# A change to a kernel

A Trainium2 kernel in raw Bass. Each change is traced through the code before it is run; then its result is given, and at the end why.

## The inputs

From the reference program:

~~~python
D_MODEL = 1024
BATCH = 1
SEQ = 256
DEPTH = 2
PLE_DIM = 256
N_NORMS = 6
EPS = 1e-6
D_RNN = 1024
N_RNN_BLOCKS = 16
RNN_BLOCK = D_RNN // N_RNN_BLOCKS
CONV_WIDTH = 4
LRU_C = 8.0
N_DIFF_HEADS = 8
DIFF_HEAD_DIM = 64
DIFF_V_DIM = 2 * DIFF_HEAD_DIM
D_QK = N_DIFF_HEADS * 2 * DIFF_HEAD_DIM
D_ATTN = N_DIFF_HEADS * DIFF_V_DIM
ROPE_THETA = 10000.0
Q_BLOCK = 128
D_FF = 3584
N_EXPERTS = 8
TOP_K = 2
N_DENSE_LAYERS = (DEPTH + 1) // 2
N_MOE_LAYERS = DEPTH // 2
D_IN = 2 * D_RNN + 2 * D_QK + D_ATTN + 2 * D_MODEL
SPLIT_POINTS = (D_RNN, 2 * D_RNN, 2 * D_RNN + D_QK, 2 * D_RNN + 2 * D_QK,
                2 * D_RNN + 2 * D_QK + D_ATTN, 2 * D_RNN + 2 * D_QK + D_ATTN + D_MODEL)
kernel_name = 'hybrid_rglru_diffattn_moe_block'
~~~

The reference program's inputs, by name, type and shape:

~~~text
x: float32 [1, 256, 1024]
p: float32 [2, 1, 256, 256]
positions: int32 [1, 256]
norm_g: float32 [2, 6, 1024]
w_in: float32 [2, 1024, 7168]
conv_w: float32 [2, 4, 1024]
conv_b: float32 [2, 1024]
lru_wa: float32 [2, 16, 64, 64]
lru_ba: float32 [2, 1024]
lru_wx: float32 [2, 16, 64, 64]
lru_bx: float32 [2, 1024]
lru_lam: float32 [2, 1024]
diff_lambda: float32 [2, 4, 64]
subln_g: float32 [2, 128]
w_proj_a: float32 [2, 1024, 1024]
w_proj_b: float32 [2, 1024, 1024]
w_out: float32 [2, 1024, 1024]
ffn_w_gate: float32 [1, 1024, 3584]
ffn_w_up: float32 [1, 1024, 3584]
ffn_w_down: float32 [1, 3584, 1024]
router_w: float32 [1, 1024, 8]
moe_w_gate: float32 [1, 8, 1024, 3584]
moe_w_up: float32 [1, 8, 1024, 3584]
moe_w_down: float32 [1, 8, 3584, 1024]
ple_w_proj: float32 [2, 256, 1024]
ple_w_gate: float32 [2, 1024, 1024]
~~~

## The kernel

This version passes the check below. Parts that the changes do not touch are left out, as marked.

~~~python
import math
from contextlib import ExitStack
import numpy as np
import concourse.bass as bass
from concourse import mybir
ALU = mybir.AluOpType
ACT = mybir.ActivationFunctionType
AX = mybir.AxisListType
F32 = mybir.dt.float32
F32R = mybir.dt.float32r
I32 = mybir.dt.int32
P = 128
D = 1024
SEQ = 256
DEPTH = 2
KT = D // P
BLK = SEQ // P
# ... lines 18 to 31 left out
RAW = 6
HC = CH // 2
SPL = 3
# ... lines 35 to 38 left out
FFN0 = PP0 + 1
GATE0 = FFN0 + FFN
BASE = (0, GATE0 + 4)
PLEP1 = BASE[1] + MIX
# ... lines 43 to 49 stand in the diff
PAIRED = (7, 8, 15, 16, 23, 24, 27)
TURN_M = (9, 12, 17, 20, 25, 28, 30)
LISTED = 16
LATE = 38
# ... lines 54 to 56 left out
assert FFN % RAW == 0 and FFN % SPL == 0
def bass_hybrid_rglru_diffattn_moe(nc, x, p, positions, norm_g, w_in, conv_w, conv_b, lru_wa, lru_ba, lru_wx,
# ... lines 59 to 62 left out
    with ctx:
        base0 = 16512
        cursor = [base0]
        def at(name, off, shape, dt=F32):
            return nc.alloc_sbuf_tensor_at(name, shape, dt, offset=off)
# ... lines 68 to 73 left out
        first = cursor[0]
        whi = [keep(f"whi{i}", [P, CH], F32R) for i in range(SPL)]
        wlo = [keep(f"wlo{i}", [P, CH], F32R) for i in range(SPL)]
        X = keep("X", [P, BLK, D])
        PF = keep("PF", [P, DEPTH, PKT, SEQ])
        IDENT = keep("IDENT", [P, P])
# ... lines 80 to 87 left out
        V2 = keep("V2", [P, P])
# ... lines 89 to 99 left out
        SM = keep("SM", [P, 144])
# ... lines 101 to 105 left out
        JINFO = keep("JINFO", [P, 5], I32)
        def beside(off, phase):
            return off + (first + phase - off) % LANE
        arena = beside(cursor[0], MOVING)
        KB = 1024
# ... lines 111 to 127 left out
        o_gel = o_rt + 16 * KB
        GEL = at("GEL", o_gel, [P, KT, SEQ])
        U = at("U", o_gel, [P, KT, SEQ])
        SQ = at("SQ", o_gel, [P, KT, SEQ])
        o_q = o_gel + 8 * KB
        Q = at("Q", o_q, [P, KT, SEQ])
        K = at("K", o_q + 8 * KB, [P, KT, SEQ])
        SGB = at("SGB", o_q + 8 * KB, [P, BLK, D])
        V = at("V", o_q + 16 * KB, [P, BLK, D])
        o_sga = o_q + 24 * KB
        SGA = at("SGA", o_sga, [P, BLK, D])
        QT = at("QT", o_sga, [P, 3, 2, SEQ])
        QW = at("QW", o_rin, [P, 4, 2, SEQ])
# ... lines 141 to 144 left out
        OALL = at("OALL", o_q, [P, HEADS, BLK, P])
        TH = K
        SPNEG = SM[:, 72:88]
        HSQ, HSD, HRS = SM[:, 120:136], SM[:, 0:16], SM[:, 16:32]
# ... lines 149 to 153 left out
        PP = (at("PP0", o_sga, [P, BLK, D]), at("PP1", o_q + 16 * KB, [P, BLK, D]))
        PHI = at("PHI", o_rt + 12 * KB, [P, PKT, SEQ], F32R)
        PLO = at("PLO", o_rt + 14 * KB, [P, PKT, SEQ], F32R)
        GROW = (at("GROW0", o_q, [P, D]), at("GROW1", a1 + 56 * KB, [P, D]), at("GROW2", o_q + 8 * KB, [P, D]),
                at("GROW3", o_q, [P, D]), at("GROW4", a0 + 12 * KB, [P, D]), at("GROW5", o_q + 8 * KB, [P, D]))
        ZG = (at("ZG0", o_q + 4 * KB, [P, D]), at("ZG1", a1 + 60 * KB, [P, D]), at("ZG2", o_q + 12 * KB, [P, D]),
              at("ZG3", o_q + 4 * KB, [P, D]), at("ZG4", a0 + 52 * KB, [P, D]), at("ZG5", o_q + 12 * KB, [P, D]))
        ZGB = {2: at("ZGB2", o_q + 16 * KB, [P, D]), 5: at("ZGB5", o_sga, [P, D])}
        SQR = (at("SQR0", o_q + 20 * KB, [P, 256]), at("SQR1", o_sga + 4 * KB, [P, 256]))
        Z = (at("Z0", o_q, [P, BLK, D]), at("Z1", a0 + 16 * KB, [P, BLK, D]))
        HF = at("HF", o_rt, [P, KT, SEQ])
        HROW = at("HROW", o_rt + 8 * KB, [P, D])
        HTOK = at("HTOK", o_gel, [P, BLK, D])
# ... lines 167 to 173 left out
        FACC = at("FACC", o_q, [P, BLK, D])
# ... lines 175 to 180 left out
        S = at("S", o_m + 2 * KB, [P, SEQ])
        JT = at("JT", o_m + 3 * KB, [P, 2 + 2 * BLK, MAX_EXTRA, EXPERTS])
        MA = at("MA", o_q + 8 * KB, [P, 2, 512])
        Y = at("Y", o_m + 4 * KB, [P, D])
        o_l = o_q + 12 * KB
        LIST = at("LIST", o_l, [P, MAX_JOBS + 1, 2])
        NEXT = at("NEXT", o_l + 128, [P, 1], I32)
# ... lines 188 to 190 left out
        RI = at("RI", o_l + 256, [P, 2, BLK, 2], I32)
        SELR = at("SELR", o_l + 896, [P, BLK, EXPERTS], F32R)
        BEFR = at("BEFR", o_l + 1024, [P, P], F32R)
        ONER = at("ONER", o_l + 1536, [P, P], F32R)
        PLACE = at("PLACE", o_l + 512, [P, 5, BLK, EXPERTS])
        assert a1 + 40 * KB <= o_q
        PT = at("PT", o_rt, [P, DEPTH * BLK, PLE])
# ... lines 198 to 207 stand in the diff
            return STAT[:, 4 + 2 * b + h:5 + 2 * b + h]
        def stat(i, b):
            return STAT[:, 8 + 2 * i + b:9 + 2 * i + b]
        BZ, DZ, RZ, BX, DX, RC = range(6)
# ... lines 212 to 216 left out
        B = [ctx.enter_context(nc.psum_tensor(f"bank{i}", [P, 512], F32)) for i in range(8)]
        def sem(name):
            return ctx.enter_context(nc.semaphore(name))
        s_w = [sem(f"s_w{i}") for i in range(RAW)]
        s_hi = sem("s_hi")
        s_lo = sem("s_lo")
        s_pe = sem("s_pe")
# ... lines 224 to 226 left out
        s_ldv = sem("s_ldv")
# ... lines 228 to 232 left out
        s_bdz = sem("s_bdz")
        s_half = sem("s_half")
        s_pool = sem("s_pool")
        s_sgn = sem("s_sgn")
        s_ac = sem("s_ac")
        s_dc = sem("s_dc")
        s_tq = sem("s_tq")
        s_tb = sem("s_tb")
        s_tc = sem("s_tc")
# ... lines 242 to 244 left out
        s_r1 = sem("s_r1")
        s_c0 = sem("s_c0")
        s_c1 = sem("s_c1")
# ... lines 248 to 378 left out
            return 4 * n + order(n, b, h)
        def xcount(n, b, h):
            return 4 * n + 2 * b + h + 1
        def pcount(n, b, h):
# ... lines 383 to 392 stand in the diff
        def rt(n):
            return RT[:, n, :, :]
        def rt1(n):
            return RT[:, n, :, 0:1]
# ... lines 397 to 407 left out
        def _(sp):
            def vectors():
                at_row = 0
                for v in (conv_w.rearrange("l j (t p) -> (l j t) p", p=P),
# ... lines 412 to 414 left out
                    sp.dma_start(R2[at_row:at_row + n, :], v).then_inc(s_ldv, 16)
                    at_row += n
            def load(b, jobs, src, k):
# ... lines 418 to 421 left out
                sp.dma_start(raw[b % RAW][:, :].rearrange("p (k n) -> p k n", k=k), src).then_inc(s_w[b % RAW], 16)
            def mixer(layer):
                b = BASE[layer]
                wi = rows(w_in[layer])
                for c in range(28):
                    if layer == 0 and c == 2:
                        vectors()
                        sp.dma_start(POSI[:, :], positions.partition_broadcast(P)[:, 0, :]).then_inc(s_ld0, 16)
                        sp.dma_start(IFR[:, :], inv_freq).then_inc(s_ld0, 16)
# ... lines 431 to 470 left out
            with sp.Fori(0, 2) as it:
                for s in range(2, 8):
                    for n, w in enumerate((gate, up)):
                        b = FFN0 + 2 * s + n
                        sp.wait_ge(s_lo, 2 * (b - RAW + 1) + 24 * it)
                        sp.dma_start(raw[b % RAW][:, :].rearrange("p (k n) -> p k n", k=8),
                                     w[:, :, bass.ds(it * 1536 + 256 * s, 256)]).then_inc(s_w[b % RAW], 16)
# ... lines 478 to 498 left out
        def _(pool):
            pool.memset(IDENT[:, :], 0.0).then_inc(s_id, 1)
# ... lines 501 to 504 left out
            pool.affine_select(out=IDENT[:, :], in_=IDENT[:, :], compare_op=ALU.not_equal, fill=1.0, base=0,
                               pattern=[[-1, P]], channel_multiplier=1).then_inc(s_id, 1)
            pool.memset(BEFORE[:, :], 1.0).then_inc(s_pool, 1)
            pool.memset(MASK[:, :], 0.0).then_inc(s_pool, 1)
            pool.memset(RIN[:, :, 0:3], 0.0).then_inc(s_pool, 1)
            pool.memset(JR[:, :, EXPERTS:], -1.0).then_inc(s_pool, 1)
# ... lines 511 to 516 left out
            pool.memset(BD[:, :, :, :], 0.0).then_inc(s_bdz, 1)
            pool.iota(IOTA[:, :], [[1, P]], base=0, channel_multiplier=0,
                      allow_small_or_imprecise_dtypes=True).then_inc(s_pool, 1)
            pool.wait_ge(s_pool, 5)
            pool.affine_select(out=BEFORE[:, :], in_=BEFORE[:, :], compare_op=ALU.is_gt, fill=0.0, base=0,
                               pattern=[[1, P]], channel_multiplier=-1).then_inc(s_pool, 1)
            pool.affine_select(out=MASK[:, P:SEQ], in_=MASK[:, P:SEQ], compare_op=ALU.is_ge, fill=NEG, base=0,
                               pattern=[[-1, P]], channel_multiplier=1).then_inc(s_pool, 1)
            angled = [0]
            def angle(ins):
                angled[0] += 1
                ins.then_inc(s_an, 1)
                pool.wait_ge(s_an, angled[0])
            def angles():
                g, magic = nc.gpsimd, 1.5 * 2.0 ** 23
                c1 = 6.28125
                c2 = math.floor((2 * math.pi - c1) * 2.0 ** 20) / 2.0 ** 20
                c3 = 2 * math.pi - c1 - c2
                whole, turned = TT[:, 1, :], TT[:, 0, :]
# ... lines 536 to 543 stand in the diff
                    angle(g.tensor_tensor(turned, turned, TT[:, 2, :], ALU.add))
                angle(g.tensor_scalar(turned, turned, 3.1415925, -3.1415925, ALU.min, ALU.max))
                angle(g.tensor_scalar(TT[:, 2, :], turned, 0.0, 2.0, ALU.is_ge, ALU.mult))
                angle(g.tensor_scalar(TT[:, 2, :], TT[:, 2, :], -1.0, None, ALU.add))
                angle(g.tensor_tensor(TT[:, 2, :], TT[:, 2, :], turned, ALU.mult))
                g.tensor_scalar(whole, TT[:, 2, :], -1.0, math.pi / 2, ALU.mult, ALU.add).then_inc(s_r0, 1)
            def gates(layer):
                for kind, w in enumerate((lru_wa, lru_wx)):
# ... lines 552 to 560 stand in the diff
                    pool.wait_ge(s_eva, eva(layer, 6 + i))
                    if i < 4:
                        pool.wait_ge(s_u, 4 * layer + 4)
                    else:
# ... lines 565 to 586 left out
            pool.wait_ge(s_pe, 2 * (FFN0 + FFN))
            gain_row(GROW[2], 0, 5, s_g)
            pool.wait_ge(s_pe, 2 * (GATE0 + 2))
            pool.memset(BD[:, :, :, :], 0.0).then_inc(s_bdz, 1)
            pool.memset(RIN[:, :, 0:3], 0.0).then_inc(s_bdz, 1)
            pool.wait_ge(s_bdz, 3)
# ... lines 593 to 609 left out
            gates(1)
# ... lines 611 to 636 left out
            def chosen():
# ... lines 638 to 642 left out
                link(folded(rt(W2), SM[:, 50:52].unsqueeze(2)))
                pool.wait_ge(s_rc, 10)
                g.tensor_tensor(SM[:, 50:52], SM[:, 50:52], STAT[:, 8 + 2 * RC:10 + 2 * RC], ALU.mult).then_inc(r_d, 1)
            first, second = PLACE[:, 2], PLACE[:, 3]
# ... lines 647 to 676 left out
            def remainders():
# ... lines 678 to 692 left out
                g.tensor_copy(JINFO[:, 1:4], SM[:, 141:144]).then_inc(r_extra, 1)
# ... lines 694 to 734 left out
        def _(act):
# ... lines 736 to 752 left out
            def hi(b, jobs=0, parts=range(2)):
                act.wait_ge(s_w[b % RAW], 16 * (b // RAW + 1) + 16 * (FFN // RAW) * jobs)
                for e in parts:
                    if not (isinstance(jobs, int) and b + FFN * jobs < SPL):
                        act.wait_ge(s_pe, 2 * (b - SPL) + e + 1 + 2 * FFN * jobs)
                    r = slice(HC * e, HC * e + HC)
                    nc.scalar.activation(whi[b % SPL][:, r], raw[b % RAW][:, r], ACT.Copy).then_inc(s_hi, 1)
# ... lines 760 to 768 left out
            def square_z(n, b, h):
                if n in (0, 3):
                    if b == 0:
                        act.wait_ge(s_z, (1 if n == 0 else 8) + h)
                    else:
                        act.wait_ge(s_pe, 2 * (BASE[n // 3] + 36 + 2 * h + 2))
                    square(B[Z_BANK[b][h]][:, :], ssz(b, h), s_zq)
                elif n == 1:
                    if (b, h) == (1, 1):
                        act.wait_ge(s_pe, 2 * (FFN0 + FFN))
# ... lines 779 to 794 left out
            def square_x(m, b):
                for h in range(2):
                    if m:
                        act.wait_ge(s_xn, xcount(m - 1, b, h))
                    else:
                        act.wait_ge(s_ldx[b], 16)
                    square(X[:, b, half(h)], ssx(b, h), s_xq)
# ... lines 802 to 806 left out
            def gained(m, b, h, dst, s):
# ... lines 808 to 810 left out
                for i in range(4):
                    t = 4 * h + i
                    ins = nc.scalar.activation(dst[:, t, P * b:P * b + P], bank[:, P * i:P * i + P], ACT.Copy,
                                               scale=gcol(layer, n, t))
                ins.then_inc(s, 1)
            def high(m, b, h):
# ... lines 817 to 847 stand in the diff
                                         ACT.Copy).then_inc(s_tc, 1)
            def pair(t, i):
                return t[:, 2 * i:2 * i + 2, :]
            def bank2(n):
# ... lines 852 to 856 left out
            def gate_functions(layer, j):
                for t in (2 * j, 2 * j + 1):
# ... lines 859 to 861 left out
                    link(nc.scalar.activation(T2[:, t, :], bank[:, 0:SEQ], ACT.Sigmoid, bias=V2[:, 80 + col:81 + col]))
                    nc.scalar.activation(IG[:, t, :], bank[:, SEQ:], ACT.Sigmoid, bias=V2[:, 96 + col:97 + col])
# ... lines 864 to 867 left out
            def decays(layer, g):
                for t in range(4 * g, 4 * g + 4):
                    col = layer * KT + t
                    ins = nc.scalar.activation(T2[:, t, :], T2[:, t, :], ACT.Exp, scale=SPNEG[:, col:col + 1])
                ins.then_inc(s_al, 1)
            def evict(layer, c, blk):
                if blk == 0:
                    act.wait_ge(s_b0, first_block(layer, c))
                else:
                    act.wait_ge(s_pe, 2 * (BASE[layer] + c + 1))
                src = straight(B[unit_bank(unit(c, blk))])
                h = column_half(c)
                if c < 16:
                    act.wait_ge(s_rc, 6 * layer + 2)
                    nc.scalar.activation(by_halves(V[:, blk, half(h)]), src, ACT.Copy,
# ... lines 883 to 892 left out
            def merged_high(layer, h, blk):
                act.wait_ge(s_mt, 4 * layer + 2 * h + blk + 1)
                nc.scalar.activation(YAH[:, 4 * h:4 * h + 4, P * blk:P * blk + P],
                                     B[M_BANK[h][blk]][:, :].rearrange("p (t s) -> p t s", t=4), ACT.Copy,
                                     scale=0.5).then_inc(s_mh, 1)
            def mixer(layer):
                b = BASE[layer]
                for c in range(MIX - 4):
                    if c in (1, 15, 21, 23, 25, 27):
                        evict(layer, c, 0)
                    if c < 35:
                        hi(b + c + SPL)
                    h = c - 18
                    if 0 <= h < HEADS:
# ... lines 907 to 910 left out
                        nc.scalar.activation(WT[:, h % 2, :], B[6][:, 0:384], ACT.Copy).then_inc(s_wc, 1)
                    h = c - 19
                    if 0 <= h < HEADS:
# ... lines 914 to 917 left out
                        nc.scalar.activation(OALL[:, h, :, :], B[7][:, 0:SEQ].rearrange("p (a n) -> p a n", a=2),
                                             ACT.Copy)
                        for a in range(BLK):
                            ins = nc.scalar.activation(OSQ[:, h % 2, P * a:P * a + P], B[7][:, P * a:P * a + P],
                                                       ACT.Square, accum_out=HSQ[:, 2 * h + a:2 * h + a + 1])
                        ins.then_inc(s_oc, 1)
# ... lines 924 to 930 stand in the diff
                        n = 8 * layer + i
                        if i >= 3:
                            act.wait_ge(s_qr, n - 2)
                        nc.scalar.activation(by_blocks(QT[:, i % 3, :, :]), in_order(c % 3),
                                             ACT.Copy).then_inc(s_eva, 1)
# ... lines 936 to 938 left out
                    elif c == 25:
                        act.wait_ge(s_y, layer + 1)
                        nc.scalar.activation(YAH[:, :, :], GEL[:, :, :], ACT.Copy).then_inc(s_yh, 1)
# ... lines 942 to 950 left out
                    if 0 <= h < HEADS:
# ... lines 952 to 954 left out
                        for m in range(2):
                            nc.scalar.activation(sc[:, P * m:P * m + P], sc[:, P * m:P * m + P], ACT.Exp,
                                                 bias=AMX[:, q, m:m + 1], scale=HD ** -0.5,
                                                 accum_out=ASUM[:, q, m:m + 1])
                        for m in range(2):
                            r = sc[:, SEQ * (m + 1):SEQ * (m + 2)]
                            ins = nc.scalar.activation(r, r, ACT.Exp, bias=AMX[:, q, 2 + m:3 + m], scale=HD ** -0.5,
# ... lines 962 to 967 left out
                    if c in (29, 30):
                        g = c - 29
                        act.wait_ge(s_ot, 2 * layer + g + 1)
                        for i in (2 * g, 2 * g + 1):
                            ins = nc.scalar.activation(YBH[:, 2 * i:2 * i + 2, :], bank2(4 + i), ACT.Copy,
                                                       scale=GSUB[:, layer:layer + 1])
                        ins.then_inc(s_ybh, 1)
                    if c == 35:
# ... lines 976 to 978 left out
                        hi(b + c + SPL)
                        merged_high(layer, 1, 1)
            def split_p(layer):
                nc.scalar.activation(PHI[:, :, :], PF[:, layer, :, :], ACT.Copy).then_inc(s_ph, 1)
            def embed(layer, b, h):
                if (b, h) == (1, 1):
                    act.wait_ge(s_pe, 2 * ((PP0, PLEP1)[layer] + 1))
                else:
                    act.wait_ge(s_pz, 3 * layer + 2 * b + h + 1)
                nc.scalar.activation(by_halves(PP[layer][:, b, half(h)]), straight(B[PP_BANK[b][h]]),
                                     ACT.Copy).then_inc(s_pp, 1)
            def gate_part(layer, jobs, q):
                if q == 0:
                    act.wait_ge(s_zh, layer + 1)
                else:
                    act.wait_ge(s_pe, 2 * ((MOE0 if layer else GATE0) + 4) + 2 * FFN * jobs)
# ... lines 995 to 997 left out
            def gate(layer, jobs, b, h):
# ... lines 999 to 1001 left out
                else:
                    act.wait_ge(s_pe, 2 * ((MOE0 if layer else GATE0) + 2 * h + 2) + 2 * FFN * jobs)
# ... lines 1004 to 1014 left out
            high(1, 0, 0)
            square_z(0, 1, 1)
            high(1, 0, 1)
            embed(0, 0, 0)
            high(1, 1, 0)
            high(1, 1, 1)
# ... lines 1021 to 1027 left out
            def dense(s, b, it):
                for n in range(2):
                    nb = b + n + SPL
                    act.wait_ge(s_w[nb % RAW], 16 * (nb // RAW + 1) + 32 * it)
                    for e in range(2):
                        act.wait_ge(s_pe, 2 * (b + n) + e + 1 + 24 * it)
                        r = slice(HC * e, HC * e + HC)
                        nc.scalar.activation(whi[nb % SPL][:, r], raw[nb % RAW][:, r], ACT.Copy).then_inc(s_hi, 1)
# ... lines 1036 to 1039 left out
                nc.scalar.activation(FH[:, bass.ds(2 * s, 2), :] if not isinstance(s, int) else pair(FH, s),
                                     FA[:, q, :].rearrange("p (t s) -> p t s", t=2), ACT.Copy).then_inc(f_h, 1)
# ... lines 1042 to 1112 left out
            def first_high(u):
                act.wait_ge(r_t, u + 1)
                nc.scalar.activation(XGH[:, 4 * u:4 * u + 4, :],
                                     B[TURN_BANK[u]][:, :].rearrange("p (t s) -> p t s", t=4),
                                     ACT.Copy).then_inc(m_gh, 1)
# ... lines 1118 to 1123 left out
            nc.scalar.activation(SM[:, 52:54], SM[:, 50:52], ACT.Exp).then_inc(r_e, 1)
# ... lines 1125 to 1128 left out
            def job(j, last):
                nc.scalar.activation(JUNK[:, :], EPSC[:, :], ACT.Silu)
                for c in range(FFN):
                    if c == FFN - 1:
                        act.wait_ge(s_pe, 2 * (MOE0 + FFN) + 2 * FFN * j)
# ... lines 1134 to 1145 left out
                    if c - 1 in TURN_M:
                        f = TURN_M.index(c - 1)
                        act.wait_ge(m_t, 7 * j + f + 1)
                        nc.scalar.activation(ATH[:, 4 * f:4 * f + 4, :], B[6][:, :].rearrange("p (t s) -> p t s", t=4),
                                             ACT.Copy).then_inc(m_th, 1)
                    if c in TURN_X:
                        u = TURN_X.index(c)
                        act.wait_ge(m_g, 2 * j + u + 1)
                        nc.scalar.activation(XGH[:, 4 * u:4 * u + 4, :],
                                             B[7][:, :].rearrange("p (t s) -> p t s", t=4), ACT.Copy).then_inc(m_gh, 1)
# ... lines 1156 to 1190 left out
        def _(dve):
# ... lines 1192 to 1203 left out
            def lo(b, jobs=0):
                for e in range(2):
                    lo_half(b, e, jobs)
# ... lines 1207 to 1216 left out
            def rest(m, b, h):
                layer, n = m // 3, 2 * (m % 3)
                dve.wait_ge(s_hh, hcount(m, b, h))
                bank = B[T_BANK[m][b][h]]
                for i in range(4):
                    t = 4 * h + i
                    ins = v.scalar_tensor_tensor(out=HL[:, t, P * b:P * b + P], in0=bank[:, P * i:P * i + P],
                                                 scalar=gcol(layer, n, t), in1=HH[:, t, P * b:P * b + P].bitcast(F32),
                                                 op0=ALU.mult, op1=ALU.subtract)
                ins.then_inc(s_hl, 1)
# ... lines 1227 to 1255 left out
            def inverse_x(m, b):
                dve.wait_ge(s_xs, 2 * ROOTS.index(m) + b + 1)
                v.reciprocal(stat(RC, b), stat(DX, b)).then_inc(s_rc, 1)
# ... lines 1259 to 1293 left out
            def convolve(layer, j):
                link(scaled(RIN[:, 2 * j:2 * j + 2, 3:], (j + 2) % 3))
                dve.sem_inc(s_evd, 1)
                if j == 0:
                    dve.wait_ge(s_bdz if layer else s_pool, 3 if layer else 7)
# ... lines 1299 to 1330 left out
            def tables_scaled(layer):
                if layer == 0:
                    dve.wait_ge(s_r1, 2)
                v.tensor_tensor(COSR[:, :], COS[:, :], RINV[:, :], ALU.mult)
                link(v.tensor_tensor(SINR[:, :], SIN[:, :], RINV[:, :], ALU.mult))
            def rotate(layer, i):
# ... lines 1337 to 1339 left out
                turned = QW[:, i % 4, :, :]
                dve.wait_ge(s_qs[i % 4], 64 * (2 * layer + i // 4 + 1))
                v.tensor_tensor(turned, turned, sin, ALU.mult)
                link(v.tensor_tensor(dst, QT[:, i % 3, :, :], cos, ALU.mult))
                v.tensor_tensor(dst, dst, turned, ALU.add).then_inc(s_qr, 1)
# ... lines 1345 to 1383 left out
            def constants():
                dve.wait_ge(s_c1, 2)
                for layer in range(DEPTH):
                    init = 0.8 - 0.6 * math.exp(-0.3 * layer)
                    link(v.tensor_tensor(NLAM[:, layer:layer + 1], SM[:, 65 + 2 * layer:66 + 2 * layer],
                                         SM[:, 64 + 2 * layer:65 + 2 * layer], ALU.subtract))
                    v.tensor_scalar(NLAM[:, layer:layer + 1], NLAM[:, layer:layer + 1], -init, None, ALU.add)
                    v.tensor_scalar(GSUB[:, layer:layer + 1], V1[:, 96 + layer:97 + layer], 1.0 - init, None, ALU.mult)
                y, s1, s2, poly = SM[:, 0:16], SM[:, 72:88], SM[:, 88:104], SM[:, 104:120]
                link(v.tensor_scalar(s1, y, 2.0, None, ALU.add))
                link(v.reciprocal(s1, s1))
                link(v.tensor_tensor(s1, s1, y, ALU.mult))
                link(v.tensor_tensor(s2, s1, s1, ALU.mult))
                link(v.tensor_scalar(poly, s2, 1.0 / 17, None, ALU.mult))
                for n in (15, 13, 11, 9, 7, 5, 3):
                    link(v.scalar_tensor_tensor(out=poly, in0=poly, scalar=1.0 / n, in1=s2, op0=ALU.add, op1=ALU.mult))
                link(v.scalar_tensor_tensor(out=poly, in0=poly, scalar=1.0, in1=s1, op0=ALU.add, op1=ALU.mult))
                link(v.scalar_tensor_tensor(out=poly, in0=poly, scalar=2.0, in1=SM[:, 32:48], op0=ALU.mult, op1=ALU.add))
                v.tensor_scalar(SPNEG, poly, -8.0, None, ALU.mult)
                v.tensor_scalar(SPLAM[:, :], poly, 4.0, None, ALU.mult).then_inc(s_c2, 1)
            def gated(layer, c, blk):
# ... lines 1405 to 1408 left out
                else:
                    dve.wait_ge(s_pe, 2 * (BASE[layer] + c + 1))
# ... lines 1411 to 1424 left out
            def mixer(layer):
                b = BASE[layer]
                for c in range(MIX - 4):
                    if c == 8:
                        input_gates(layer)
                    if c in (29, 31, 33, 35):
                        gated(layer, c, 0)
                    if 16 <= c < 24:
# ... lines 1433 to 1448 stand in the diff
                                        ALU.mult).then_inc(s_hrc, 1)
                    if 8 <= c < 16:
                        rotate(layer, c - 8)
                    if 16 <= c < 20:
# ... lines 1453 to 1481 left out
                    if c == 35:
# ... lines 1483 to 1486 left out
                        lo(b + c + SPL)
# ... lines 1488 to 1498 left out
            def embedded_part(layer, q):
# ... lines 1500 to 1508 left out
                    v.tensor_tensor_reduce(SQR[layer][:, :], z, z, 1.0, 0.0, ALU.mult, ALU.add,
                                           LAST[:, 0:1]).then_inc(s_zd, 1)
                    if n == 2:
                        mean_last(n)
# ... lines 1513 to 1528 stand in the diff
            v.scalar_tensor_tensor(out=SM[:, 16:32], in0=lam, scalar=-1.0, in1=lam, op0=ALU.mult, op1=ALU.min)
            v.tensor_scalar(SM[:, 32:48], lam, -1.0, 0.0, ALU.mult, ALU.max)
            dl = DL[:, :, :].rearrange("p (a b) d -> p a b d", b=2)
            link(v.tensor_tensor(TT[:, 3, :].rearrange("p (a d) -> p a d", a=4), dl[:, :, 0, :], dl[:, :, 1, :],
# ... lines 1533 to 1538 stand in the diff
            lo(MIX - 1)
            lo(PP0)
            mean_z(0, 0).then_inc(s_zb, 1)
            gain_z(0, 0, 1)
            add_z(0, 0)
            gain_z(0, 1, 0)
            lo(FFN0)
            rest(1, 0, 0)
# ... lines 1547 to 1549 left out
            rest(1, 0, 1)
            rest(1, 1, 0)
            rest(1, 1, 1)
            lo(FFN0 + 1)
            for b in range(BLK):
                mean_x(1, b)
            lo(FFN0 + 2)
            def dense(s, b, it):
                q = (b - FFN0) // 2 % 2
                fs, fa = (t[:, q, :].rearrange("p (t s) -> p t s", t=2) for t in (FS, FA))
                for n in range(2):
                    nb = b + n + SPL
                    for e in range(2):
                        dve.wait_ge(s_hi, 2 * nb + e + 1 + 24 * it)
                        r = slice(HC * e, HC * e + HC)
                        v.tensor_tensor(wlo[nb % SPL][:, r], raw[nb % RAW][:, r], whi[nb % SPL][:, r].bitcast(F32),
# ... lines 1566 to 1594 left out
            for d in range(12):
                lo(FFN0 + GU + d + SPL)
# ... lines 1597 to 1602 left out
            rest(2, 0, 0)
# ... lines 1604 to 1607 left out
            rest(2, 0, 1)
            lo(GATE0 + 2)
            rest(2, 1, 0)
            rest(2, 1, 1)
            for b in range(BLK):
                bias_x(2, b)
            for b in range(BLK):
                inverse_x(2, b)
            lo(GATE0 + 3)
# ... lines 1617 to 1713 left out
            def job(j, last):
                for c in range(FFN):
# ... lines 1716 to 1721 left out
                    if c in PAIRED:
# ... lines 1723 to 1725 left out
                        dve.wait_ge(s_pe, 2 * (MOE0 + up + 1) + 2 * FFN * j)
# ... lines 1727 to 1792 left out
        def _(pe):
# ... lines 1794 to 1818 left out
            def chunk8(b, x, bank, ready=None, jobs=0, turns=0):
                for k in range(KT):
# ... lines 1821 to 1828 left out
                    if k % 4 == 3:
                        ins.then_inc(s_pe, 1)
            def chunk8_joined(b, banks, it):
                for k in range(KT):
                    if k % 4 == 0:
                        split(b, k // 4, 0, it)
                    for t in range(2):
                        cols = slice(256 * k + P * t, 256 * k + P * t + P)
                        mm(B[banks[t]][:, :], whi[b % SPL][:, cols], HHL[:, :, k, :].rearrange("p h (a n) -> p h n a", a=2),
                           start=k == 0, stop=False, skip_group_check=True)
                        ins = mm(B[banks[t]][:, 0:SEQ], wlo[b % SPL][:, cols], turns(HH[:, k, :]), start=False,
                                 stop=k == KT - 1, skip_group_check=True)
                    if k % 4 == 3:
                        ins.then_inc(s_pe, 1)
            def chunk8_first(b, m, bank, jobs=0):
                out = [B[bank][:, SEQ * t:SEQ * t + SEQ] for t in range(2)]
                for k in range(KT):
# ... lines 1846 to 1849 left out
                    for t in range(2):
                        cols = slice(256 * k + P * t, 256 * k + P * t + P)
                        mm(out[t], whi[b % SPL][:, cols], turns(HH[:, k, :]), start=k == 0 and t == 0, stop=False,
                           skip_group_check=True)
                        mm(out[t], wlo[b % SPL][:, cols], turns(HH[:, k, :]), start=False, stop=False,
                           skip_group_check=True)
                for k in range(KT):
                    if k % 4 == 0:
                        pe.wait_ge(s_hl, hcount(m, 1, k // 4))
                    for t in range(2):
                        cols = slice(256 * k + P * t, 256 * k + P * t + P)
                        ins = mm(out[t], whi[b % SPL][:, cols], turns(HL[:, k, :]), start=False, stop=k == KT - 1,
                                 skip_group_check=True)
                    if k % 4 == 3:
                        ins.then_inc(s_pe, 1)
            def tokens8(b, x, blk, k0, bank, release, ready=None, jobs=0, middle=None):
                for k in range(4):
# ... lines 1867 to 1872 left out
                    if release and k % 2 == 1:
                        ins.then_inc(s_pe, 1)
# ... lines 1875 to 1877 left out
            def tokens8_first(b, m, blk, h, bank, release, jobs, middle=None):
                x = slice(P * blk, P * blk + P)
                pe.wait_ge(s_hh, hcount(m, blk, h))
                for k in range(4):
                    if k % 2 == 0:
                        split(b, k // 2, jobs)
                    mm(B[bank][:, :], HH[:, 4 * h + k, x], turns(whi[b % SPL][:, half(k)]), start=k + h == 0,
                       stop=False, skip_group_check=True)
                    mm(B[bank][:, :], HH[:, 4 * h + k, x], turns(wlo[b % SPL][:, half(k)]), start=False, stop=False,
# ... lines 1887 to 1890 left out
                for k in range(4):
                    ins = mm(B[bank][:, :], HL[:, 4 * h + k, x], turns(whi[b % SPL][:, half(k)]), start=False,
                             stop=h == 1 and k == 3, skip_group_check=True)
                    if release and k % 2 == 1:
                        ins.then_inc(s_pe, 1)
                return ins
            def turn_x(m, b, h, free=None):
                if m:
                    pe.wait_ge(s_xn, xcount(m - 1, b, h))
                else:
                    pe.wait_ge(s_ldx[b], 16)
                if m in (1, 2) and b == 1:
                    pe.wait_ge(s_hl, hcount(m, 0, h))
                if m == 4 and b == 1:
                    pe.wait_ge(s_hf, h + 1)
                for i in range(4):
                    t = 4 * h + i
                    ins = nc.tensor.transpose(B[T_BANK[m][b][h]][:, P * i:P * i + P], X[:, b, P * t:P * t + P],
                                              IDENT[:, :])
                ins.then_inc(s_tp, 1)
# ... lines 1911 to 1913 left out
            def inverse_row(m, bank):
                pe.wait_ge(s_rc, 2 * m + 2)
                for b in range(BLK):
                    ins = nc.tensor.transpose(B[bank][:, P * b:P * b + P], stat(RC, b).to_broadcast([P, P]),
                                              IDENT[:, :])
# ... lines 1919 to 1921 left out
                    mm(B[0][:, 0:P], ONES[:, :], ONES[:, :], start=True, stop=True)
            pe.wait_ge(s_id, 3)
            warm(IDLE[0])
            pe.wait_ge(s_id, 4)
# ... lines 1926 to 1934 stand in the diff
                    r = [slice(P * blk, P * blk + P) for blk in range(BLK)]
                    for blk in range(BLK):
                        pe.wait_ge(s_hh, hcount(0, blk, n))
                        for k in range(4):
                            if k % 2 == 0:
                                split(n, k // 2)
# ... lines 1941 to 1946 stand in the diff
                            ins = mm(B[blk][:, :], HL[:, 4 * n + k, r[blk]], turns(whi[n][:, half(k)]), start=False,
                                     stop=n == 1 and k == 3, skip_group_check=True)
                            if blk == 1 and k % 2 == 1:
# ... lines 1950 to 1959 stand in the diff
                    for k in range(PKT):
                        for b in range(BLK):
                            ins = nc.tensor.transpose(B[4 + layer][:, SEQ * k + P * b:SEQ * k + P * b + P],
                                                      PT[:, BLK * layer + b, P * k:P * k + P], IDENT[:, :])
                    ins.then_inc(s_tq, 1)
# ... lines 1965 to 1990 left out
            def turn(layer, h):
# ... lines 1992 to 1996 left out
                for i, c in enumerate((0, SEQ, SEQ + P)):
                    ins = nc.tensor.transpose(B[6][:, P * i:P * i + P], sc[:, c:c + P], IDENT[:, :])
# ... lines 1999 to 2012 left out
            def turn_heads(layer, g):
                pe.wait_ge(s_yf, 2 * layer + g + 1)
                for i in range(8 * g, 8 * g + 8):
                    ins = nc.tensor.transpose(B[4 + i // 4][:, P * (i % 4):P * (i % 4) + P], OALL[:, i // 2, i % 2, :],
                                              IDENT[:, :])
# ... lines 2018 to 2040 left out
            def values_first():
                b, m = BASE[1], 3
                for blk in range(BLK):
# ... lines 2044 to 2057 left out
                    for n in range(2):
                        pe.wait_ge(s_hl, hcount(m, blk, n))
                        for k in range(4):
                            ins = mm(B[blk][:, :], HL[:, 4 * n + k, x], turns(whi[(b + n) % SPL][:, half(k)]), start=False,
                                     stop=n == 1 and k == 3, skip_group_check=True)
                            if blk == 1 and k % 2 == 1:
                                ins.then_inc(s_pe, 1)
# ... lines 2065 to 2132 left out
            def embed(layer):
                b = (PP0, PLEP1)[layer]
                pe.wait_ge(s_pl, layer + 1)
                for blk in range(BLK):
                    for h in range(2):
                        last = (blk, h) == (1, 1)
                        for k in range(PKT):
# ... lines 2140 to 2143 left out
                            if last:
                                ins.then_inc(s_pe, 1)
# ... lines 2146 to 2155 left out
            def embed_gates(b, jobs, layer):
                m = 3 * layer + 2
                tokens8_first(b, m, 0, 0, PP_BANK[0][0], False, jobs)
                tokens8_first(b + 1, m, 0, 1, PP_BANK[0][0], False, jobs, lambda: turn_x(m, 1, 0)).then_inc(s_z, 1)
# ... lines 2160 to 2164 left out
                for q in range(2):
                    if q:
                        pe.wait_ge(s_pg, 5 * layer + 1)
                    for k in range(KT):
# ... lines 2169 to 2173 left out
                        if q and k % 2 == 1:
                            ins.then_inc(s_pe, 1)
# ... lines 2176 to 2214 left out
            for d in range(12):
                pe.wait_ge(f_l, d + 1)
                for k in range(2):
# ... lines 2218 to 2220 left out
                    ins.then_inc(s_pe, 1)
            pe.wait_ge(f_l, 14)
            for blk in range(BLK):
                for h in range(2):
                    for d in (12, 13):
                        for k in range(2):
                            ins = down(d, k, blk, h)
                            if (blk, h) == (1, 1):
                                ins.then_inc(s_pe, 1)
# ... lines 2230 to 2267 left out
            with pe.Fori(0, jobs) as j:
                for c in range(FFN):
# ... lines 2270 to 2273 left out
                    if c < WIDE:
# ... lines 2275 to 2277 left out
                        for k in range(2):
# ... lines 2279 to 2284 left out
                            ins.then_inc(s_pe, 1)
                    elif c < GU:
# ... lines 2287 to 2290 left out
                        for k in range(4):
# ... lines 2292 to 2296 left out
                            if k % 2 == 1:
                                ins.then_inc(s_pe, 1)
                    else:
# ... lines 2300 to 2304 left out
                        for k in range(2):
# ... lines 2306 to 2310 left out
                            ins.then_inc(s_pe, 1)
# ... lines 2312 to 2364 left out
~~~

## The check

Each version is built for the chip and then run in the instruction-level simulator with its race detector on. The run must end, and the outputs must be finite and agree with the reference within bounds. A version can fail by a data race, a semaphore race, a deadlock, NaN or inf, wrong values, a read of memory that it has not written, or a refusal by the build. The simulator fills memory that was never written with NaN and refuses most reads of bytes that still belong to an earlier tile. The race detector takes semaphore waits and drains, with what follows from them, as order. Queue order serves between TensorE's matmuls and transposes, except in the row-tile case below; on another engine it does not order a compute instruction's write after an earlier compute instruction's read, whatever the distance. It also counts as data races, when nothing orders them, two engines on one PSUM bank and 32-partition quadrant, reads included; two matmuls from different row tiles of one tiling mode into one bank and quadrant; and two Pool instructions in which different Q7 cores both read or both write the same 16 partitions, the cores being counted from each operand's start partition. A wait on an engine's compute instruction covers its earlier compute instructions. Most reads of SBUF or PSUM bytes last written under another tensor's name are refused, padding included.

## Change 1, to the kernel above

~~~diff
--- before.py
+++ after.py
@@ -43,7 +43,7 @@
 MOE0 = PLEP1 + 1
 COLUMNS = (4, 4, 1, 1, 1, 1, 2, 2, 2, 2, 3, 3, 3, 3, 4, 4, 0, 0, 0, 0, 5, 5, 5, 5, 6, 6, 6, 6)
 N_LD0, N_LD1, N_LD2, N_LDV = 2, 2, 2, 5
-IDLE = (12, 12)
+IDLE = (7, 15)
 TURN_X = (32, 34)
 WIDE = 24
 GATED = (3, 4, 11, 12, 19, 20, 25)
@@ -198,10 +198,10 @@
         R1 = at("R1", o_rt + 4 * KB, [98, P])
         R2 = at("R2", o_rt + 5 * KB, [P, P])
         DL = at("DL", o_rt + 6 * KB, [P, DEPTH * 4, HD])
-        POSI = at("POSI", o_gel, [P, SEQ], I32)
-        POSF = at("POSF", o_gel + KB, [P, SEQ])
-        TT = at("TT", o_gel + 2 * KB, [P, 4, SEQ])
-        IFR = at("IFR", o_gel + 6 * KB, [P, 1])
+        POSI = at("POSI", o_q, [P, SEQ], I32)
+        POSF = at("POSF", o_q + KB, [P, SEQ])
+        TT = at("TT", o_q + 2 * KB, [P, 4, SEQ])
+        IFR = at("IFR", o_q + 6 * KB, [P, 1])
         def ssz(b, h):
             return STAT[:, 2 * b + h:2 * b + h + 1]
         def ssx(b, h):
@@ -383,10 +383,12 @@
             return {2: 0, 4: 5, 5: 9}[n] + order(n, b, h)
         def part(q):
             return slice(512 + 256 * q, 768 + 256 * q)
+        def turned(m, b, h):
+            return 2 * b + h + 1 if m else 2 * h + b + 1
         def hcount(m, b, h):
-            return 4 * (m if m < 4 else m - 1) + 2 * b + h + 1
+            return 4 * (m if m < 4 else m - 1) + turned(m, b, h)
         def tcount(m, b, h):
-            return 4 * m + 2 * b + h + 1
+            return 4 * m + turned(m, b, h)
         block = ctx.enter_context(nc.Block())
         ROOTS = (0, 2, 4, 5)
         LG, RANK, O1, O2, W1, W2, RK, CNT, TMP = range(9)
@@ -536,8 +538,7 @@
                 pool.wait_ge(s_ld0, 16 * N_LD0)
                 angle(g.tensor_copy(POSF[:, :], POSI[:, :]))
                 angle(g.tensor_scalar(turned, POSF[:, :], IFR[:, 0:1], None, ALU.mult))
-                angle(g.tensor_scalar(whole, turned, 1.0 / (2 * math.pi), None, ALU.mult))
-                angle(g.tensor_scalar(whole, whole, magic, None, ALU.add))
+                angle(g.tensor_scalar(whole, turned, 1.0 / (2 * math.pi), magic, ALU.mult, ALU.add))
                 angle(g.tensor_scalar(whole, whole, -magic, None, ALU.add))
                 for c in (c1, c2, c3):
                     angle(g.tensor_scalar(TT[:, 2, :], whole, -c, None, ALU.mult))
@@ -552,9 +553,10 @@
                     pairs = w[layer].rearrange("(t h) c d -> h c t d", h=2)
                     for h in range(2):
                         pool.dma_start(BD[HD * h:HD * h + HD, kind, :, HD * h:HD * h + HD], pairs[h]).then_inc(s_bd, 16)
+            pool.wait_ge(s_bdz, 1)
+            pool.wait_ge(s_w[2], 16)
+            gates(0)
             angles()
-            pool.wait_ge(s_bdz, 1)
-            gates(0)
             def exchange(layer):
                 for i in range(8):
                     n = 8 * layer + i
@@ -817,31 +819,31 @@
                 gained(m, b, h, HH, s_hh)
             act.wait_ge(s_id, 3)
             table(ACT.Sqrt)
-            square_x(0, 0)
             act.wait_ge(s_tq, 1)
             nc.scalar.activation(V1[:, :], B[3][:, 0:98], ACT.Copy).then_inc(s_tc, 1)
             act.wait_ge(s_tc, 1)
             high(0, 0, 0)
+            high(0, 1, 0)
             high(0, 0, 1)
             hi(0)
-            high(0, 1, 0)
             high(0, 1, 1)
             hi(1)
+            square_x(0, 0)
+            act.wait_ge(s_tq, 2)
+            nc.scalar.activation(V2[:, :], B[3][:, 128:256], ACT.Copy).then_inc(s_tc, 1)
             square_x(0, 1)
             hi(2)
-            act.wait_ge(s_tq, 2)
-            nc.scalar.activation(V2[:, :], B[3][:, 128:256], ACT.Copy).then_inc(s_tc, 1)
             for b in range(BLK):
                 root_x(0, b)
+            act.wait_ge(s_c0, 1)
+            nc.scalar.activation(SM[:, 0:16], SM[:, 16:32], ACT.Exp).then_inc(s_c1, 1)
+            nc.scalar.activation(SM[:, 64:68], SM[:, 68:72], ACT.Exp).then_inc(s_c1, 1)
             def sines():
                 act.wait_ge(s_r0, 1)
                 act.wait_ge(s_sgn, 4)
                 nc.scalar.activation(SIN[:, :], TT[:, 0, :], ACT.Sin, scale=SGN[:, 0:1]).then_inc(s_r1, 1)
                 nc.scalar.activation(COS[:, :], TT[:, 1, :], ACT.Sin).then_inc(s_r1, 1)
-            def constants():
-                act.wait_ge(s_c0, 1)
-                nc.scalar.activation(SM[:, 0:16], SM[:, 16:32], ACT.Exp).then_inc(s_c1, 1)
-                nc.scalar.activation(SM[:, 64:68], SM[:, 68:72], ACT.Exp).then_inc(s_c1, 1)
+            def turned_p():
                 for n in range(2):
                     act.wait_ge(s_tq, 3 + n)
                     nc.scalar.activation(PF[:, n, :, :], B[4 + n][:, :].rearrange("p (t s) -> p t s", t=2),
@@ -924,7 +926,8 @@
                     if c in (1, 15, 21, 23, 25, 27):
                         evict(layer, c, 1)
                     if c == 1 and layer == 0:
-                        constants()
+                        turned_p()
+                    if c == 3 and layer == 0:
                         sines()
                     if 6 <= c < 14:
                         i = c - 6
@@ -1433,16 +1436,17 @@
                         mask_max(layer, c - 16)
                     if 17 <= c < 25:
                         difference(layer, c - 17)
-                    if c < 35:
+                    first = layer == 0 and 2 <= c < 6
+                    if c < 35 and not first:
                         lo(b + c + SPL)
                     if c == 2:
                         inverse_row(2 * layer + 1, 3)
+                    if first:
+                        dve.wait_ge(s_pe, 2 * (b + c + 1))
                     if 2 <= c < 6:
-                        if c == 2 and layer == 0:
-                            dve.wait_ge(s_r1, 2)
                         convolve(layer, c - 2)
-                    if c == 1 and layer == 0:
-                        constants()
+                    if first:
+                        lo(b + c + SPL)
                     if c == 6:
                         tables_scaled(layer)
                         v.tensor_scalar(HALVED, STAT[:, 8 + 2 * RC:10 + 2 * RC], 0.5, None,
@@ -1513,16 +1517,13 @@
                 last_g[1][1] = mark(v.tensor_tensor(ZGB[n][:, part(q)], z, GROW[n][:, part(q)], ALU.mult))
             dve.wait_ge(s_tc, 1)
             rest(0, 0, 0)
+            rest(0, 1, 0)
+            lo(0)
             rest(0, 0, 1)
-            lo(0)
-            rest(0, 1, 0)
             rest(0, 1, 1)
             lo(1)
             for b in range(BLK):
                 bias_x(0, b)
-            lo(2)
-            for b in range(BLK):
-                inverse_x(0, b)
             dve.wait_ge(s_tc, 2)
             dve.wait_ge(s_ldl, 16)
             lam = V2[:, 112:128]
@@ -1533,6 +1534,10 @@
                                  ALU.mult))
             v.tensor_reduce(SM[:, 68:72], TT[:, 3, :].rearrange("p (a d) -> p a d", a=4), AX.X,
                             ALU.add).then_inc(s_c0, 1)
+            lo(2)
+            for b in range(BLK):
+                inverse_x(0, b)
+            constants()
             mixer(0)
             split_p(0)
             gain_z(0, 0, 0)
@@ -1926,9 +1931,9 @@
             turn_x(0, 0, 0)
             pe.wait_ge(s_ld1, 16 * N_LD1)
             nc.tensor.transpose(B[3][:, 0:98], R1[:, :], IDENT[0:98, 0:98]).then_inc(s_tq, 1)
+            turn_x(0, 1, 0)
             turn_x(0, 0, 1)
-            for h in range(2):
-                turn_x(0, 1, h)
+            turn_x(0, 1, 1)
             warm(IDLE[1])
             def first_chunks():
                 for n in range(2):
@@ -1941,6 +1946,10 @@
                             for w in (whi, wlo):
                                 mm(B[blk][:, :], HH[:, 4 * n + k, r[blk]], turns(w[n][:, half(k)]),
                                    start=n == 0 and k == 0 and w is whi, stop=False, skip_group_check=True)
+                    if n == 0:
+                        pe.wait_ge(s_ldv, 16 * N_LDV)
+                        pe.wait_ge(s_pool, 7)
+                        nc.tensor.transpose(B[3][:, 128:256], R2[:, :], IDENT[:, :]).then_inc(s_tq, 1)
                     for blk in range(BLK):
                         pe.wait_ge(s_hl, hcount(0, blk, n))
                         for k in range(4):
@@ -1950,10 +1959,6 @@
                                 ins.then_inc(s_pe, 1)
                         if blk == 0 and n == 1:
                             ins.then_inc(s_b0, 1)
-                    if n == 0:
-                        pe.wait_ge(s_ldv, 16 * N_LDV)
-                        pe.wait_ge(s_pool, 7)
-                        nc.tensor.transpose(B[3][:, 128:256], R2[:, :], IDENT[:, :]).then_inc(s_tq, 1)
             def turn_p():
                 pe.wait_ge(s_ld2, 16 * N_LD2)
                 for layer in range(DEPTH):
~~~

### Trace

1. The hunks, in order.
 - `IDLE` goes from (12, 12) to (7, 15): the count of warm matmuls into B[0].
 - `POSI`, `POSF`, `TT` and `IFR` move from `o_gel` to `o_q`, with the same shapes.
 - `turned(m, b, h)` is new. It changes `hcount` and `tcount` for m = 0.
 - Pool: two `tensor_scalar` calls are fused. `gates(0)` runs before `angles()`, behind a new wait on `s_w[2]`.
 - ACT start: the order of `high`, `square_x`, the V2 copy and the two Exp calls changes.
 - ACT mixer: `turned_p()` runs at c = 1 and `sines()` at c = 3.
 - DVE mixer: for layer 0 and c = 2..5, `lo` follows `convolve`, with a new `s_pe` wait. The `s_r1` wait is gone.
 - DVE start: the `rest` order changes, the lambda work moves ahead of `lo(2)`, and `constants()` runs before `mixer(0)`.
 - PE: the turn order changes, and the R2 transpose moves into the middle of the n = 0 pass.

2. Counts for m = 0. `2 * h + b + 1` gives (b,h) = (0,0):1, (1,0):2, (0,1):3, (1,1):4. PE issues `turn_x` as (0,0), (1,0), (0,1), (1,1). ACT's `high` and DVE's `rest` use the same order, so `s_tp`, `s_hh` and `s_hl` all match. `first_chunks` waits 1 and 2 at n = 0, then 3 and 4 at n = 1. A wait on (1,0) at 2 still covers both blocks of half 0. For m > 0 the formula is the old one.

3. Does the name `turned` clash? `angles` and `rotate` each assign their own local `turned` and call neither count. `hcount` resolves in the outer function. In DVE's `mixer`, `first` is a local; `beside` reads the outer one. No printed line rebinds either in the outer scope.

4. Memory of the moved tiles. POSI takes o_q+0..1K, POSF 1..2K, TT 2..6K and IFR starts at 6K. Q spans o_q..+8K. K and SGB start at +8K, V at +16K, QT at +24K. GROW0, ZG0, FACC and OALL lie over these bytes but come later: OALL is first written at c = 19. Layer 0's early evictions (c < 16) write V, which is disjoint. Q appears to be written by `rotate`, from c = 8.
 - Is that write after the last TT read? `tables_scaled` at c = 6 does `dve.wait_ge(s_r1, 2)`. `s_r1` comes from the two Sin activations, which follow `act.wait_ge(s_r0, 1)`, the last Pool instruction of `angles`. That chain covers Pool's and ACT's accesses.
 - TT row 3 is read by DVE's own reduce, and queue order does not protect a later write. The reduce raises `s_c0`, ACT waits for it and raises `s_c1`, and `constants` waits `s_c1` at 2. It is ordered.

5. The removed wait. `if c == 2 and layer == 0: dve.wait_ge(s_r1, 2)` kept U (o_gel) off TT. TT no longer lies there, so the hazard is gone. Parts of `convolve` are left out, so any scratch it uses cannot be checked; the printed alias `TH = K` is at +8K, clear of TT.

6. The fused `tensor_scalar`: turned · 1/(2π), then + 1.5·2^23. The result is stored as fp32 before −magic is added in a separate instruction, so it still rounds to an integer. Each step still waits on `s_an`, which settles the Q7 cores.

7. Pool's new order. `s_bdz` at 1 precedes the BD DMAs. `s_w[2]` at 16: load 2 is the first on that semaphore, and load 8 waits for `s_lo` of chunk 2, which follows `hi(2)`, which needs load 2 landed. Only one DMA can therefore meet 16. SP issues load 2 with no wait on Pool in the printed lines, so there is no cycle. `angles` then waits on `s_ld0`, filled by SP at c = 2.

8. R2's transpose into B[3][:, 128:256]. ACT read B[3][:, 0:98] earlier. PE has passed `s_hh` at 1 and 2, and `high(0,0,0)` follows the V1 copy on ACT, so that read is complete.
 - Could bank 3 be one of m = 0's turn banks, read by DVE in `rest`? T_BANK is left out, but R1 is transposed into bank 3 right after the first turn and ACT copies it while later turns run. A turn bank of 3 would already clash in the version before, which passes. The open groups in B[0] and B[1] are untouched by a transpose into bank 3.
 - The next PE write to bank 3, `inverse_row`, waits `s_rc` at 2. That follows `root_x`, issued after the V2 copy on ACT.

9. Start-up cycle check.
 - ACT: V1, `high` (0,0), (1,0), (0,1), `hi(0)`, `high(0,1,1)`, `hi(1)`, `square_x(0,0)`, then a wait on `s_tq` 2. PE needs `s_hh` 2, hi/lo of chunk 0, `s_ldv` and `s_pool` 7. DVE gives `lo(0)` after two rests that need `s_hh` 1 and 2 only. It is met.
 - ACT goes on: V2 (`s_tc` 2), `square_x(0,1)`, `hi(2)`, `root_x` (needs `bias_x`, which DVE issues after `lo(1)`), then waits `s_c0`. DVE passes `bias_x`, `s_tc` 2 and `s_ldl`, and raises `s_c0`. `lo(2)` needs `hi(2)`, and `inverse_x` needs `root_x`; both are ahead on ACT. `constants` needs `s_c1` 2, which ACT raises before `hi(3)`. No cycle.
 - The issue of the DL load behind `s_ldl` is left out. It would matter only if it stood behind a load that needs `lo(2)`; nothing shown says so.

10. DVE mixer, c = 2: the new wait is `s_pe` ≥ 6, chunk 2 complete. That is the value that `hi(5)` waited for (2·(5−3)+1+1 = 6), formerly inherited through `lo(5)`. At c = 5 it is 12, and `hi(8)` gives 12 too. The bank read in `scaled` is thus still behind PE.
 - Can `inverse_row` before `lo(5)` hang? It needs PE's row transposes. Chunk 5 reuses bank 2, which `convolve(0)` frees with `s_evd`, so those transposes have to stand before chunk 5's writes and need no `lo` later than lo(4), from c = 1. It closes. c = 3 and 4 go likewise: chunk c+3 waits for `convolve` and then `lo`, both on DVE in that order.

11. ACT mixer. `turned_p` waits `s_tq` 3 and 4 at the place where `constants` did, so the PE side is unchanged. `sines` at c = 3 precedes DVE's c = 6 wait. Reaching c = 3 needs `hi(6)`, i.e. chunk 3, which needs lo(3). Nothing there depends on `s_r1`.

12. Constants moved early: SM[:, 0:16] is written by Exp after `s_c0`; V1 and V2 are covered by `s_tc` 1 and 2. HSD reuses SM 0:16 only at the heads.

13. Weighing. No printed line leads to a fault. The riskiest new access is Q written over TT, closed by `dve.wait_ge(s_r1, 2)` in `tables_scaled`. The remaining doubt is in left-out lines: scratch in `convolve`, and where DL is loaded. The forecast is a pass.

Verdict before the run: it passes the check (chance of passing: 82 in 100).

### Result

The version passed the check. It also gave the right result on a Trainium2 chip.

## Why change 1 passed

A near version failed with a data race:

~~~text
PsumBankConflict: PSUM bank conflict (core 0): DVE READ(bank2) and the earlier PE WRITE(bank2) both use PSUM bank 2, partitions 0-31, and nothing orders them: the earlier instruction is PE instruction #146 and engine DVE is only synchronized with PE instructions through #122.
Prior Instruction I-7368 :  PE Matmult out=[dt.float32@bank2_set+256:[[512, 128], [1, 256]]] in=[dt.float32r@HHL_91_set+1792:[[4096, 128], [1, 128], [128, 2]], dt.float32r@wlo2_60_set+1920:[[2048, 128], [1, 128]]] start_tensor_calc=False stop_tensor_calc=True tile_size=(128, 128) tile_position=(0, 0)  update:S[s_pe]++1
[cut]
~~~

From that version to this one:

~~~diff
--- before.py
+++ after.py
@@ -1442,4 +1442,6 @@
                     if c == 2:
                         inverse_row(2 * layer + 1, 3)
+                    if first:
+                        dve.wait_ge(s_pe, 2 * (b + c + 1))
                     if 2 <= c < 6:
                         convolve(layer, c - 2)
~~~

The easiest place to break was the start of the DVE mixer in layer 0. `convolve` evidently reads a chunk's projection out of PSUM through `scaled`, whose body is left out. Before the change, `lo(b + c + SPL)` stood ahead of it. At c = 2 that is `lo(5)`, which by the pattern waits for `hi(5)`, and ACT's `hi(5)` waits for `s_pe` at 2·(5−3)+1+1 = 6, the end of chunk 2. So the read was ordered behind the matmuls only by way of `lo`. The change moves `lo` behind `convolve` for c = 2 to 5 and so removes that order.

The added `dve.wait_ge(s_pe, 2 * (b + c + 1))` puts it back: 6, 8, 10 and 12, the same values that `hi(5)` to `hi(8)` wait for.

The near version lacks only this wait. Its message names a PE write of bank 2 that reads `wlo2` at +1920 and `HHL` at +1792, which is k = 7, t = 1, the last matmul of chunk 2, with `s_pe` raised on it. DVE was synchronised with PE through #122, and this was #146. The DVE reader is likely `convolve(0, 0)`; the message does not print that instruction.

The deciding rule, that two engines on one PSUM bank and quadrant must be ordered, reads included, is in the check and in the Trainium skill's PSUM page, which describes a hardware error for it. The near version on a chip: not run.

The trace in hindsight. The forecast was right. Step 10 decided it: it saw that the bank read had been protected "formerly inherited through `lo(5)`", and matched 6 at c = 2 and 12 at c = 5 against `hi(5)` and `hi(8)`. Steps resting on left-out lines or a guess include step 4 on Q as the target of `rotate`, step 5 on what `convolve` writes, step 7 on load 8's wait, step 8 on T_BANK and on `inverse_row` being the next writer of bank 3, step 9 on where the DL load is issued, and step 10 on chunk 5 reusing bank 2 and on the body of `scaled`. The pass settles, for the simulator, the doubts over scratch in `convolve` and over the DL load; the separate chip run gave the right result.

To carry over. When a step is moved ahead of another on the same engine, list the waits that it inherited from the one it passed, here `s_pe` through `lo` and `hi`, and check that each PSUM read is still ordered behind the PE write that it needs, here by an explicit wait of the same value.
